# A change to a kernel

A Trainium2 kernel in raw Bass. Each change is traced through the code before it is run; then its result is given, and at the end why.

## The inputs

From the reference program:

~~~python
D_MODEL = 2048
BATCH = 1
SEQ = 256
DEPTH = 1
N_MEM = 256
D_MIX = 2 * D_MODEL
D_SSD = D_MIX // 2
D_SC = D_MIX - D_SSD
SSD_HEADDIM = 64
SSD_HEADS = D_SSD // SSD_HEADDIM
SSD_GROUPS = 4
SSD_STATE = 128
SSD_CONV = 4
SSD_CHUNK = 256
D_XBC = D_SSD + 2 * SSD_GROUPS * SSD_STATE
DT_MIN = 1e-3
DT_MAX = 1e-1
SC_CONV = 3
SC_GROUPS = 16
XA_HEADS = 4
XA_HEADDIM = 128
D_XA = XA_HEADS * XA_HEADDIM
D_FF = ((8 * D_MODEL + 3 * 256 - 1) // (3 * 256)) * 256
NORM_EPS = 1e-5
D_IN_PROJ = D_SSD + D_XBC + SSD_HEADS + 3 * D_SC
IN_SPLITS = [D_SSD,
             D_SSD + D_XBC,
             D_SSD + D_XBC + SSD_HEADS,
             D_SSD + D_XBC + SSD_HEADS + D_SC,
             D_SSD + D_XBC + SSD_HEADS + 2 * D_SC]
D_MIX_2 = D_MODEL
D_POOL = D_MIX_2 // 4
D_HYENA = 3 * D_MIX_2 // 8
D_GMLP = D_MIX_2 - D_POOL - D_HYENA
POOL_WINDOWS = (2, 4, 8, 16)
N_POOL_GROUPS = len(POOL_WINDOWS)
POOL_GROUP_DIM = D_POOL // N_POOL_GROUPS
HYENA_GROUP_DIM = 128
CHUNK = 128
def setup_inputs(seed=0):
    out = dict(first_inputs(seed))
    for name, value in second_inputs(seed + 1).items():
        if name != "x":
            out[name + "_2"] = value
    return out
def setup_inputs(seed=0):
    import zlib
    import numpy as np
    out = dict(_drawn_inputs(seed))
    spreads = {}
    factors = {'ssd_conv_b': 3.171,
     'd_skip': 6.956,
     'ssd_norm': 4.543,
     'sc_norm': 4.616,
     'mem_norm': 8.0,
     'norm_xa': 8.0,
     'norm_ffn': 4.46,
     'pool_b_2': 6.734,
     'hy_short_b_2': 8.0,
     'hy_filt_freq1_2': 8.0,
     'hy_filt_freq2_2': 23.059,
     'gm_ln_g_2': 3.082,
     'gm_ln_b_2': 8.0,
     'ffn_conv_b_2': 5.179,
     'norm_ffn_2': 3.046}
    for name, (base, spread) in spreads.items():
        noise = np.random.default_rng([zlib.crc32(name.encode()), seed]).standard_normal(out[name].shape)
        drawn = base * np.exp(spread * noise) if base else spread * noise
        out[name] = __import__('jax').numpy.asarray(drawn.astype(out[name].dtype))
    for name, factor in factors.items():
        out[name] = (out[name] * factor).astype(out[name].dtype)
    return out
~~~

## The kernel

This version passes the check below. Parts that the changes do not touch are left out, as marked.

~~~python
import concourse.bass as bass
from concourse import mybir
F32 = mybir.dt.float32
F32R = mybir.dt.float32r
ALU = mybir.AluOpType
ACT = mybir.ActivationFunctionType
AX = mybir.AxisListType
D = 2048
FT = 44
UN = 1024
NRAW = 4
NW = 4
AHEAD = 3
SC = 128.0 ** -0.5
PARAMS = [
    ("norm_mix", 16), ("conv_w", 96), ("conv_b", 24), ("ssd_norm", 16), ("d_skip", 16),
    ("sc_w", 48), ("sc_norm", 16), ("mem_norm", 16), ("norm_xa", 16), ("norm_ffn", 16),
    ("norm_final", 16), ("norm_mix_2", 16), ("pool_b", 4), ("pool_scale", 4), ("hy_w", 54),
    ("hy_b", 18), ("hy_skip", 6), ("norm_ffn_2", 16), ("fc_w", 264), ("fc_b", 88),
    ("dt_bias", 1), ("a_log", 1), ("f_b1", 1), ("f_fr1", 1), ("f_b2", 1),
    ("f_fr2", 1), ("rcnt", 64),
]
POFF = {}
_o = 0
for _n, _c in PARAMS:
    POFF[_n] = _o
    _o += _c
NPAR = _o
MAP = {}
_o = 0
for _n, _c in [("hT", 4096), ("X1", 8192), ("XG", 8192), ("raw", NRAW * UN), ("wh", NW * UN), ("wl", NW * UN),
               ("par", NPAR), ("ident", 128), ("ones", 128), ("gg", 16), ("T", 13 * 256), ("R", 6 * 264), ("RS", 512),
               ("A", 13824)]:
    MAP[_n] = _o
    _o += (_c + 7) // 8 * 8
NWORDS = _o
class Col:
    def __init__(self, n, kind, i, src, c, groups, X, w, kn, ph, pair):
        self.n, self.kind, self.i, self.src, self.c = n, kind, i, src, c
        self.groups, self.X, self.w, self.kn, self.ph = groups, X, w, kn, ph
        self.pair = n % 2 if pair is None else pair
        self.before = self.behind = None
class Waits:
    def __init__(self, e):
        self.e, self.passed = e, {}
    def wait_ge(self, sem, n):
        if self.passed.get(id(sem), 0) < n:
            self.e.wait_ge(sem, n)
            self.passed[id(sem)] = n
EVAC = ("k", "u", "c", "b", "bc", "xs", "z", "q", "gate", "up", "hv", "hx1", "hx0", "pool", "gu")
CONV = {"c": 3, "bc": 4, "xs": 4, "hv": 3, "hx1": 3, "hx0": 3, "gate2": 3, "up2": 3}
PATTERN = {2: "CCCCCCCC", 3: "CCSCSCSC"}
NG = 9
NS = 4
def columns():
    cols, units = [], []
    def add(kind, i, src, c, groups, X, ph, w=256, kn=4, pair=None, run=True):
        col = Col(len(cols), kind, i, src, c, list(groups), X, w, kn, ph, pair)
        col.before = ([None] + [d for d in cols if d.pair == col.pair])[-1]
        cols.append(col)
        if run:
            units.extend((col, g) for g in col.groups)
        return col
    side = [add("u", 0, "w_sc", 0, range(4), "1", 0, run=False), add("c", 0, "w_sc", 16, range(4), "1", 0, run=False),
            add("b", 0, "w_sc", 8, range(4), "1", 0, pair=2, run=False)]
    units.extend((col, g) for g in range(4) for col in side)
    for j in range(1, 8):
        add("u", j, "w_sc", j, range(4), "1", 0)
        add("c", j, "w_sc", 16 + j, range(4), "1", 0)
        add("b", j, "w_sc", 8 + j, range(4), "1", 0)
        if j == 1:
            add("dt", 0, "w_dt", 0, range(2), "1", 0, w=128, kn=8)
    for c in range(4):
        add("bc", c, "w_zx", 16 + c, range(4), "1", 0)
    for g in range(4):
        for c in range(2):
            add("xs", 2 * g + c, "w_zx", 8 + 2 * g + c, range(4), "1", 0)
        for c in range(2):
            add("z", 2 * g + c, "w_zx", 2 * g + c, range(4), "1", 0)
        if g == 1:
            for c in range(8):
                add("r", c, "w_osc", c, (0, 1), "S", 0)
    for c in range(8):
        add("r", c, "w_osc", c, (2, 3), "S", 0)
    for c in range(8):
        add("r", c, "w_ossd", c, (0, 1), "Y", 0)
    for c in range(8):
        add("rn", c, "w_ossd", c, (2, 3), "Y", 1)
        if c % 4 == 3:
            add("k", c // 4, "w_k", c // 4, range(4), "M", 0)
    for c in range(2):
        add("q", c, "w_q", c, range(4), "1", 1)
    add("v", 0, "w_v", 0, range(8), "M", 0, w=512, kn=2)
    wo = [add("rn", c, "w_o", c, (0,), "O", 2, pair=2 + (c + 1) % 2 if c else None, run=False) for c in range(8)]
    side = [add("gate", 0, "w_gate", 0, range(4), "1", 2, run=False), add("up", 0, "w_up", 0, range(4), "1", 2, run=False)]
    units.extend((col, 0) for col in wo[0:4])
    for g in range(4):
        units.extend((col, g) for col in side)
        if g < 2:
            units.extend((col, 0) for col in wo[4 + 2 * g:6 + 2 * g])
    chunks = [range(8 * c, 8 * c + 8) for c in range(4)] + [range(32, 36), range(36, 44)]
    def group(q, ph):
        col = add("G", q, "w_gu", q - 2, (), "1", ph, w=512, pair=4, run=False)
        pattern = PATTERN.get(q, "SCSCSCSC")
        summed = iter(range(pattern.count("S")))
        plain = iter(range(pattern.count("S"), 8))
        for kind in pattern:
            if kind == "S":
                j = next(summed)
                units.extend((col, (part, j)) for part in "bacd")
            else:
                j = next(plain)
                units.extend((col, ("C", k)) for k in (2 * j, 2 * j + 1))
        return col
    def ffn1(ph, wg, wu, wd, after):
        for p in range(1, 4):
            add("gate", p, wg, p, range(4), "1", ph)
            add("up", p, wu, p, range(4), "1", ph)
        for q in range(2, 2 + NG):
            col = group(q, ph)
            if q in (2, 10):
                continue
            for c in range(8) if q == 3 else range(0, 4) if q % 2 == 0 else range(4, 8):
                add("r", c, wd, c, [k // 4 for k in chunks[q // 2 - 1][::4]], "F0", ph, pair=c % 2).behind = col
        for c in range(8):
            add("r", c, wd, c, (8,), "F0", ph, pair=c % 2).behind = col
        for c in range(8):
            add("rn", c, wd, c, (9, 10), "F0", after)
    def ffn2(ph, wg, wu, wd, after):
        done = 0
        for p in range(FT // 2):
            add("gate", 22 + p, wg, p, range(4), "1", ph)
            add("up", 22 + p, wu, p, range(4), "1", ph)
            while done < 4 and chunks[done][-1] < 2 * p:
                turned("o", chunks[done], wd, ph)
                done += 1
        turned("o", chunks[4], wd, ph)
        turned("on", chunks[5], wd, after)
    def turned(kind, chunk, wd, ph):
        for c in range(4):
            add(kind, c, wd, c, [k // 2 for k in chunk[::2]], "F1", ph, w=512, kn=2, pair=c if c > 1 else None)
    ffn1(2, "w_gate", "w_up", "w_down", 3)
    for kind, base, n in (("hv", 8, 3), ("hx1", 5, 3), ("gv", 14, 0), ("hx0", 2, 3), ("pool", 0, 2), ("gu", 11, 3)):
        for c in range(n):
            add(kind, c, "w_in_2", base + c, range(4), "1", 3)
        if kind == "gv":
            add("gv", 0, "w_gv0", 0, range(8), "1", 3, w=512, kn=2)
            add("gv", 1, "w_gv1", 0, range(4), "1", 3)
    for c in range(8):
        add("r", c, "w_out_2", c, (0, 1), "Z", 3)
    for c in range(8):
        add("rn", c, "w_out_2", c, (2, 3), "Z", 4)
    ffn2(4, "w_gate_2", "w_val_2", "w_down_2", 5)
    for col in cols:
        mine = [u for u, (c, g) in enumerate(units) if c is col]
        col.first, col.last = mine[0], mine[-1]
    return cols, units
COLS, UNITS = columns()
NU = len(UNITS)
def part(u):
    c, g = UNITS[u]
    return g[0] if c.kind == "G" else None
def loads():
    what, slot, free, nth = [], {}, [], {}
    for u, (c, g) in enumerate(UNITS):
        n = len(what)
        if part(u) == "b":
            q = len(nth) // 4
            what += [(c.src, c.c, 2 * g[1]), (c.src, c.c, 2 * g[1] + 1)]
            assert n % NRAW < NRAW - 1
            slot.update({u: n + 1, u + 1: n, u + 2: n, u + 3: n})
            nth.update({v: q for v in range(u, u + 4)})
            free += [(u + 1, 3 * q + 1), (u + 1, 3 * q + 3)]
        elif part(u) in (None, "C"):
            what.append((c.src, c.c, g[1] if c.kind == "G" else g))
            slot[u] = n
            free.append((u, 0))
    return what, slot, free, nth
LOADS, SLOT, FREE, NTH = loads()
GROUPS = [c for c in COLS if c.kind == "G"]
def jobs(u):
    c, (what, j) = UNITS[u]
    if what == "C":
        return [("P2", (j, 0), 1), ("P4", (j, 1), 1), ("P3", (j, 0), 0), ("P8", (j, 1), 0)]
    return {"b": [("P3", ("S", 3), 0), ("P2", (2 * j + 1, 0), 1)],
            "a": [("P1", (2 * j, 0), 0)],
            "c": [("P5", ("S", 0), 0), ("P7", ("S", 2), 1)],
            "d": [("P6", ("S", 1), 0), ("P4", (2 * j + 1, 1), 1)]}[what]
ENDS = {}
for _u in range(NU):
    if UNITS[_u][0].kind == "G":
        for _key, _, _ in jobs(_u):
            _c = UNITS[_u][0].i
            ENDS[_c, _key] = (ENDS.get((_c, _key), (_u,))[0], _u)
def of(kind):
    return [c for c in COLS if c.kind == kind]
def convs(col):
    return CONV.get(col.kind + "2" if col.kind in ("gate", "up") and col.ph == 4 else col.kind, 0)
def tables():
    ev = cv = rt = rd = 0
    EV, CV, RT, RD, prev = {}, {}, {}, {}, {}
    last = {}
    taken = {}
    for c in COLS:
        if c.kind in EVAC:
            ev += 2
        if convs(c):
            cv += 2 * (convs(c) - 1)
        if c.kind == "r":
            rt += 2
            rd += 2
        if c.kind == "rn":
            rd += 2 if c.src == "w_o" else 4
        if c.kind in ("o", "on") and c.c < 2:
            rd += 2
        EV[c.n], CV[c.n], RT[c.n], RD[c.n] = ev, cv, rt, rd
        for what, has in (("EV", c.kind in EVAC or c.kind == "r" or (c.kind == "rn" and c.ph == 3)), ("R", convs(c)),
                          ("S", c.kind in ("c", "b", "bc", "xs", "gate", "up", "hx1", "pool", "gu") or (c.kind == "rn" and c.i))):
            if has:
                prev[what, c.n] = last.get((what, c.n % 2))
                last[what, c.n % 2] = c
        if c.kind in ("r", "rn"):
            for i in range(2):
                prev["h", c.n, i] = taken.get(2 * c.c + i)
                taken[2 * c.c + i] = c if c.kind == "r" else None
    return EV, CV, RT, RD, prev
EVN, CVN, RTN, RDN, PREV = tables()
U_OSC = [[c for c in COLS if c.src == "w_osc"][7].last, [c for c in COLS if c.src == "w_osc"][-1].last]
U_OSSD = [c for c in COLS if c.src == "w_ossd"][-1].last
U_X1 = [max(c.last for c in COLS if c.X == "1" and c.ph == ph) for ph in range(5)]
U_O = [c for c in COLS if c.src == "w_o"][-1].last
U_V = of("v")[0].last
U_O0 = [c for c in COLS if c.src == "w_o"][0].first
U_DOWN = [[c for c in COLS if c.src == w] for w in ("w_down", "w_down_2")]
U_SUM = {c.i: max([u for u in range(c.first, c.last) if part(u) == "d"], default=None) for c in GROUPS}
U_OUT2 = [c for c in COLS if c.src == "w_out_2"][-1].last
SSD0 = {}
def slot_reader(f, kt):
    if kt < 16:
        return U_O if f == 0 else U_OUT2
    return [c for c in U_DOWN[f] if c.groups[0] * c.kn <= kt - 16 < (c.groups[-1] + 1) * c.kn][-1].last
def schedule():
    at = {}
    def put(s, piece, i):
        at.setdefault(s, []).append((piece, i))
    for k in range(4):
        put(-1, "split0", k)
        put(-1, "xgain", k)
    for k in range(4, 8):
        put(-1, "split0", k)
    for u, step in enumerate((0, 1, 2, 3, 3)):
        put(step, "split", u + 2)
    for step in range(4, NU - 3):
        put(step, "split", step + 3)
    for u in range(NU):
        if part(u) == "b":
            put(u - 3, "tc", u)
            put(u - 2, "td", u)
    for j in range(NS):
        s = GROUPS[0].first + 7 + 2 * j
        if j:
            put(s, "sb2", j - 1)
        put(s, "sb0", j)
        put(s + 1, "sb1", j)
        if j == NS - 1:
            put(s + 2, "sb2", j)
    for c in GROUPS:
        e = c.last
        if not U_SUM[c.i]:
            put(e + 1, "gsilu1", c)
            put(e + 1, "gprod", c)
            put(e + 3, "gtr", c)
            put(e + 4, "gsplit", c)
            continue
        put(U_SUM[c.i] + 1, "gsum0", c)
        put(U_SUM[c.i] + 2, "gsum1", c)
        put(e + 1, "gsum2", c)
        put(e + 2, "gsum3", c)
        put(e + 2, "gsilu1", c)
        put(e + 3, "gprod", c)
        put(e + 4, "gtr", c)
        put(e + 5, "gsplit", c)
    for k, step in enumerate((0, 0, 1, 1, 3, 3, 4, 4, 5, 6, 6, 7)):
        put(step, "xgain", 4 + k)
    for p, step in enumerate((2, 2, 3, 4, 5, 5, 6, 7)):
        put(step, "nsq", (0, p))
    put(8, "nadd", 0)
    put(9, "nmm", 0)
    def root(step, ni, d=(0, 1, 1, 2)):
        put(step, "nfin", ni)
        put(step + d[0], "nroot", ni)
        put(step + d[1], "nfinb", ni)
        put(step + d[2], "nbc", ni)
        put(step + d[3], "ntr", ni)
        put(step + d[3] + 1, "nrs", ni)
    root(10, 0)
    for st in range(2):
        put(40 + st, "tload", st)
        put(47 + 2 * st, "tsq", st)
    root(50, 1, (1, 2, 3, 5))
    s = of("z")[-1].last
    for j, d in ((0, 18), (3, 19), (1, 25), (2, 27)):
        put(s + d, "mload", j)
    for p, d in enumerate((21, 22, 24, 25, 33, 35, 37, 39)):
        put(s + d, "mgain", 2 * p)
        put(s + d + 1, "mgainl", 2 * p)
    for c in COLS:
        e = c.last
        es = max(e + 1, {"u": 13, "c": 13, "b": 14, "hv": U_DOWN[0][-1].last + 8}.get(c.kind, 0))
        if c.kind in ("gate", "up"):
            es = max(es, U_O + 7 if c.ph == 2 else U_OUT2 + 7)
        if c.kind in EVAC:
            put(e + 1, "ev", c)
            put(es, "evs", c)
        if c.kind == "v":
            put(e, "vcopy", 0)
            put(e + 1, "vcopy", 1)
        if c.kind == "dt":
            for n, d in enumerate((2, 7, 8, 12, 14, 18, 19)):
                put(e + d, "dt%d" % n, c)
            put(e + 16, "acsw", 0)
        if c.kind == "c":
            put(es + 1, "cmul", c)
            put(es + 2, "conv", c)
        if c.kind == "b":
            put(es + 1, "bmul", c)
            put(es + 2, "bsq", c)
            put(es + 3, "bsql", c)
            put(es + 5, "bmm", c)
            put(es + 6, "brs", c)
            put(es + 7, "brsa", c)
            put(es + (10 if c.i == 7 else 9), "brs2", c)
            put(es + (14 if c.i == 7 else 11), "bsplit", c)
        if c.kind in ("bc", "xs"):
            put(e + 2, "conv", c)
            put(e + 3, "silu", c)
        if c.kind == "bc" and c.i == 3:
            for g in range(4):
                put(e + 5, "cbm", g)
                put(e + 6 + g // 2, "cbv", g)
        if c.kind == "z":
            put(e + 2, "zsilu", c)
            if c.i % 2:
                for q in range(4):
                    j, n = 2 * c.i - 2 + q, 8 if c.i < 7 else 6
                    b = e + 3 + n * (q // 2)
                    SSD0[j] = b
                    put(b - 6 + q % 2, "ssdl", j)
                    put(b, "ssd0", j)
                    put(b + 1 + q % 2, "ssd1", j)
                    put(b + 2 + 2 * (q % 2), "ssd2", j)
                    put(b + n, "ssd3", j)
                    put(b + n + 1, "ssd4", j)
                    put(b + n + 2, "ssd5", j)
                    put(b + n + 3, "ssd6", j)
                b = e + (16 if c.i < 7 else 12)
                g = c.i // 2
                gs = {0: (0,), 1: (1,), 2: (), 3: (2, 3)}[g]
                for g in gs:
                    put(b + 8, "sn0", g)
                    put(b + 10, "sn1", g)
                    put(b + 11, "sn1b", g)
                    put(b + 12, "snb", g)
                    put(b + 13, "snt", g)
                    put(b + 14, "snc", g)
                for m in range(2 * len(gs)):
                    s = max(b + 15, U_OSC[gs[0] // 2] + 1) + m
                    put(s, "sn2", (gs[m // 2], m % 2))
                    put(s + 1, "sn2h", (gs[m // 2], m % 2))
                    put(s + 2, "sn2l", (gs[m // 2], m % 2))
        if c.kind == "r":
            put(e + 1, "res", c)
        if c.kind == "rn":
            put(e + 1, "resn", c)
            d = 1 if c.i == 7 else 2
            put(e + d, "gain", c)
            ni = c.ph + 1
            put(e + d, "nsq", (ni, c.i))
            if c.ph == 3:
                put(e + d, "nsq2", c.i)
            if c.i == 7:
                if c.ph == 3:
                    put(e + 2, "nadd2", 0)
                    put(e + 3, "nmm2", 0)
                put(e + 2, "nadd", ni)
                put(e + 3, "nmm", ni)
                root(e + 4, ni, (0, 1, 1, 3 if ni == 4 else 2))
                if c.src == "w_out_2":
                    for q in range(4):
                        put(e + 14 + 8 * (q // 2), "htr", q)
                    for q in range(2):
                        for st in range(2):
                            put(e + 15 + 2 * q + st, "hev", (q, st))
                    put(e + 16, "gload", 0)
                if c.ph == 3:
                    put(e + 5, "nfin2", 0)
                    put(e + 6, "nfin2b", 0)
                    put(e + 6, "nbc2", 0)
                    put(e + 7, "ntr2", 0)
                    put(e + 8, "nrs2", 0)
# ... lines 401 to 456 left out
        if c.kind == "hv" and c.i == 0:
            put(c.first, "bload", 0)
        if c.kind == "hx1":
            put(e + 3, "zmul", c)
# ... lines 461 to 484 left out
                put(b + 10 + n, "gm", n)
        if c.kind == "pool":
            if c.i == 0:
                for n in range(3):
                    put(c.first + (13, 17, 25)[n], "hout", n)
                    put(c.first + (14, 18, 26)[n], "houth", n)
            for i in range(2):
                put(e + 2 + i, "pool0", 2 * c.i + i)
                put(e + 5 + i, "pool1", 2 * c.i + i)
                put(e + 6 + i, "pool2", 2 * c.i + i)
        if c.kind == "gu":
            put(e + 2, "ugelu", c)
            put(e + 3, "umul", c)
            put(e + 4, "umulh", c)
    for step in at:
        at[step].sort(key=lambda p: (p[0] not in ("ev", "res", "resn", "ores", "vcopy", "vgelu", "nrs", "nrs2") and p != ("nadd", 0)) + (p[0] == "ssd3"))
    return at
ONE = [(k, 0, m) for k in range(8) for m in range(2)]
EVEN = [(k, i, m) for k in range(4) for i in range(2) for m in range(2)]
HEAD = ([(k, i, m) for m in range(2) for k in range(2) for i in range(2)] + [(2, i, m) for m in range(2) for i in range(2)] +
        EVEN[12:])
TWOS = [(k, i, m) for k in range(4) for m in range(2) for i in range(2)]
OTHER = {"nmm", "nmm2", "ntr", "ntr2", "snt", "bmm", "dt5", "cbm", "ssd0", "ssd3", "sn0", "fz1m", "fz2m", "fhm", "fkm", "ztm", "zfm", "zim",
         "gmm", "pool1", "att0", "att3", "htr", "gtr"}
def unit_orders():
    broken = {s + 1: {piece for piece, i in PLAN[s]} & OTHER for s in STEPS if s >= 0}
    starts = sorted({0, *(s for s, other in broken.items() if other and s < NU),
                     *(u for u in range(1, NU) if UNITS[u - 1][0].src in ("w_v", "w_o", "w_down_2", "w_gv1", "w_gu") and
                       UNITS[u][0].src != UNITS[u - 1][0].src)})
    order = []
    for a, b in zip(starts, starts[1:] + [NU]):
        if broken.get(a, set()) - {"bmm", "fhm"}:
            order += [TWOS if q == 0 else HEAD if q % 4 == 1 else EVEN for q in range(b - a)]
        else:
            order += [HEAD if q % 4 == 0 else EVEN for q in range(b - a)]
    order[0] = EVEN
    return order
PLAN = schedule()
STEPS = sorted(PLAN)
ORDER = unit_orders()
XCH = ((0, 1), (1, 2), (2, 4), (4, 8), (8, 12), (12, 16))
def halves(u):
    return 4 * u + 4 if u < 2 else u + 7
def program(nc, T_):
    guards = []
    def sem(name):
        g = nc.semaphore(name)
        guards.append(g)
        return g.__enter__()
    BASE = (nc.sbuf_base + 31) // 32 * 32
    slab = nc.sbuf_tensor("slab", [128, NWORDS + 8], F32)
    slab.__enter__()
    def at(name, words, dt=F32, base=None):
        return nc.alloc_sbuf_tensor_at(name, [128, words], dt, offset=4 * MAP[base or name] + BASE)
    hT = at("hT", 4096)
    X1 = at("X1", 8192, F32R)
    XG = at("XG", 8192, F32R)
    Gf = at("Gf", 8192, F32, base="XG")
    raw = at("raw", NRAW * UN)
    wh = at("wh", NW * UN, F32R)
    wl = at("wl", NW * UN, F32R)
    par = at("par", NPAR)
    ident = at("ident", 128)
    ones = at("ones", 128)
    gg = at("gg", 16)
    Tt = at("T", 13 * 256)
    Rt = at("R", 6 * 264)
    RS = at("RS", 512)
    A = at("A", 13824)
    XM = at("XM", 13824, F32R, base="A")
    pguards = [nc.psum_tensor(f"ps{i}", [128, 512], F32) for i in range(8)]
    banks = [g.__enter__() for g in pguards]
    d_raw = [sem(f"d_raw{i}") for i in range(NRAW)]
    d_x = [sem(f"d_x{i}") for i in range(len(XCH))]
    d_part = [sem(f"d_part{i}") for i in range(4)]
    d_par0, d_par, d_ident, d_mask, d_f1, d_f2, d_b2 = (sem("d_" + n) for n in ("par0", "par", "ident", "mask", "f1", "f2", "b2"))
    d_out = [sem(f"d_out{i}") for i in range(3)]
    hi, lo, mm, mm0, mmv = sem("hi"), sem("lo"), sem("mm"), sem("mm0"), sem("mmv")
    evA, evD, evS, cvA, cvV = (sem(n) for n in ("evA", "evD", "evS", "cvA", "cvV"))
    rA, rD, rP = sem("rA"), sem("rD"), sem("rP")
    mh, ml, x1h, x1l = sem("mh"), sem("ml"), sem("x1h"), sem("x1l")
    bsh, bsl, yh, yl, oh, ol, ph, pl, poh, pol, hoh, hol, guh, gul = (sem(n) for n in (
        "bsh", "bsl", "yh", "yl", "oh", "ol", "ph", "pl", "poh", "pol", "hoh", "hol", "guh", "gul"))
    sq, acc, fold, nmm, nsq, nv = (sem(n) for n in ("sq", "acc", "fold", "nmm", "nsq", "nv"))
    sq2, acc2, fold2, nmm2, fA, fv, hA, hP = (sem(n) for n in ("sq2", "acc2", "fold2", "nmm2", "fA", "fv", "hA", "hP"))
    s_ones, s_pad, s_gg, vc = (sem(n) for n in ("ones", "pad", "gg", "vc"))
    d_tok, tsq, nbc, ntr, nrs = [sem(f"d_tok{i}") for i in range(2)], sem("tsq"), sem("nbc"), sem("ntr"), sem("nrs")
    snb, snt, snc = (sem(n) for n in ("snb", "snt", "snc"))
    cG, bG, bsq, bsqV, gn, brA, br = (sem(n) for n in ("cG", "bG", "bsq", "bsqV", "gn", "brA", "br"))
    dtA, dtV, dtP, xbc, cb, cbv, zs = (sem(n) for n in ("dtA", "dtV", "dtP", "xbc", "cb", "cbv", "zs"))
    d_acs, d_bb = sem("d_acs"), [sem(f"d_bb{i}") for i in range(3)]
    sT, sx, sR, sE, sMg, sMv, sY, s4, s5, sS, s6 = (sem(n) for n in (
        "sT", "sx", "sR", "sE", "sMg", "sMv", "sY", "s4", "s5", "sS", "s6"))
    snm, snA, snv, yv = (sem(n) for n in ("snm", "snA", "snv", "yv"))
    qk, sm, dv, ex, pt, ptc, pv = (sem(n) for n in ("qk", "sm", "dv", "ex", "pt", "ptc", "pv"))
    gs, pr = sem("gs"), sem("pr")
    fP, fV, fl, fsA, fsV = sem("fP"), sem("fV"), sem("fl"), sem("fsA"), sem("fsV")
    zm, zP, zA, zfP, zfA, zfV, zkV, zkG, ziP, ziV, hoV = (sem(n) for n in (
        "zm", "zP", "zA", "zfP", "zfA", "zfV", "zkV", "zkG", "ziP", "ziV", "hoV"))
    vg_s, lnV, lnA, lnG, gP, gV, ug, um = (sem(n) for n in ("vg", "lnV", "lnA", "lnG", "gP", "gV", "ug", "um"))
    pV, pP, p2V = (sem(n) for n in ("pV", "pP", "p2V"))
    htP, htA, og, outA, outV = (sem(n) for n in ("htP", "htA", "og", "outA", "outV"))
    tS, gE, gD, gT, sbA, sbV = ex, sm, dv, qk, pt, ptc
    TS, GE, GD, GT, SBA, SBV = 8, 16, 16, 4, 4, 4
    def gE0(c):
        return GE + sum(3 if U_SUM[d.i] else 2 for d in GROUPS[:c.i - 2])
    def gD0(c):
        return GD + sum(10 if U_SUM[d.i] else 2 for d in GROUPS[:c.i - 2])
    def P(name, i=0, p=128):
        return par[0:p, POFF[name] + i:POFF[name] + i + 1]
    def a_(off, n, p=128):
        return A[0:p, off:off + n]
    def tile(i, n=1):
        return Tt[:, 256 * i:256 * (i + n)]
    def EVb(c, i=0, n=1):
        return tile(2 * (c.n % 2) + i, n)
    def Sb(c, i=0, n=1):
        return tile(4 + 2 * (c.n % 2) + i, n)
    def Rb(c, i):
        k = 2 * (c.n % 2) + i
        return Rt[:, 264 * k:264 * k + 264]
    def hp(q, st):
        return hT[:, 1024 * q + 512 * st:1024 * q + 512 * st + 512]
    def ocol(a, st, n=1):
        return vT[:, 160 + a + st:160 + a + st + n]
    gfin = lambda q: a_(4096 + 512 * q, 512)
    def bank(c, i):
        return banks[2 * c.pair + i]
    def dx(k):
        return d_x[[k < b for a, b in XCH].index(True)]
    def hk(k, n=1):
        return hT[:, k * 256:(k + n) * 256]
    def Xhi(X, k):
        return X[:, k * 512:k * 512 + 256]
    def Xlo(X, k):
        return X[:, k * 512 + 256:k * 512 + 512]
    def rsb(ni):
        i = (ni + 1) % 2
        return RS[:, 256 * i:256 * i + 256]
    gU, gV_, gW, gX = (tile(4 + 2 * i, 2) for i in range(4))
    Tc, Td = a_(7680, 1024), a_(8704, 1024)
    Sx = lambda j: XM[:, 3584 + 1024 * j:4608 + 1024 * j]
    F2 = lambda k: XG[:, 512 * (k % 16):512 * (k % 16) + 1024].rearrange("p (k n) -> p k n", k=2)
    def gbank(c, key):
        if c.i == 2:
            gate, up = [d for d in COLS if d.kind in ("gate", "up") and d.ph == 2][-2:]
            return {"P2": bank(gate, 0), "P4": bank(gate, 1), "P3": bank(up, 0), "P8": bank(up, 1)}[key]
        return banks[{"P1": 0, "P6": 1, "P5": 2, "P7": 3, "P2": 4, "P3": 5, "P4": 6, "P8": 7}[key]]
    def tbank(c, m):
        return banks[m if c.i == 2 else 4 + m]
    def source(u):
        r, what = SLOT[u] % NRAW, part(u)
        if what == "c":
            return Tc
        if what == "d":
            return Td
        return raw[:, r * UN + (512 if what == "a" else 0):(r + 1) * UN]
    def parted(ring, u):
        b = u % NW
        return ring[:, b * UN:b * UN + (512 if part(u) == "a" else UN)]
    memT = a_(8192, 4096)
    tok = lambda st: a_(4096 + 2048 * st, 2048)
    MORD = (0, 1, 2, 3, 12, 13, 14, 15, 4, 5, 6, 7, 8, 9, 10, 11)
    kT = lambda i: a_(12288 + 256 * i, 256)
    vv = lambda mt: Gf[:, 2048 + 512 * mt:2560 + 512 * mt]
    VC = of("v")[0]
    Uo, Co, Vo = ([a_(o + 256 * i, 256) for i in range(2)] for o in (12288, 12800, 13312))
    V2 = a_(13312, 512)
    gsh, gsl, onesr = XM[:, 0:512], XM[:, 512:1024], XM[:, 1024:1152]
    gsq, gv_, gu_, gy_ = (a_(2048 + 512 * i, 512) for i in range(4))
    XS = lambda j: a_(2048 + 256 * (j % 8), 256)
    ZS = lambda j: a_(4096 + 256 * (j % 8), 256)
    BT = lambda g: a_(6144 + 256 * g, 256)
    CT = lambda g: a_(7168 + 256 * g, 256)
    cbm = lambda g: a_(8192 + 384 * g, 384)
    mask = a_(9728, 384)
    dtb = [a_(10112 + 256 * i, 256, 32) for i in range(8)]
    acs = dtb[7]
    dcol = a_(12160, 128)
    Dd = lambda q: a_((10112, 12288)[q], 768)
    Mm = lambda q: a_((10880, 13056)[q], 768)
    xdt = lambda q: a_((11648, 6144)[q], 256)
    bb = lambda q: a_(6400 + 512 * q, 512)
    acs_dram = nc.dram_tensor("acs_rows", (16, 512), F32).ap()
    sacc = lambda g: tile(8 + g % 2)
    srs = lambda g: Rt[:, 264 * (4 + g % 2) + 3:264 * (4 + g % 2) + 259]
    vT = tile(12)
    qT = lambda hd: Gf[:, 3072 + 256 * hd:3328 + 256 * hd]
    Pp = lambda hd: Gf[:, 4096 + 512 * hd:4608 + 512 * hd]
    PT = lambda hd: Gf[:, 6144 + 512 * hd:6656 + 512 * hd]
    st_ = lambda hd, st, i: a_(13312 + 16 * hd + 8 * st + i, 1)
    KS = a_(0, 3072).rearrange("p (m c) -> p m c", m=4)
    Fm, IF = a_(3072, 512), a_(3584, 512)
    dec, w3, hf = a_(5888, 1536), a_(7424, 1536), a_(8960, 3072)
    feat, w1, w2 = a_(12032, 256, 33), a_(12288, 64, 33), a_(12352, 128, 64)
    fz, fk_, fz2 = a_(12480, 256, 64), a_(12736, 256), a_(12992, 256)
    w3h, w3l, fzs = XM[:, 4096:5632], XM[:, 7424:8960], XM[:, 13248:13504]
    fmh, fml = XM[:, 13312:13824], XM[:, 3072:3584]
    fsh = lambda st, q: XM[:, (4096, 7424)[q] + 768 * st:(4096, 7424)[q] + 768 * st + 768]
    fsl = lambda st, q: XM[:, 5888 + 768 * st:6656 + 768 * st] if q == 0 else XM[:, 8960 + 1536 * st:9728 + 1536 * st]
    zth, ztl = XG[:, 2048:3584], XM[:, 8960:10496]
    zT = lambda e_: a_(5888 + 256 * e_, 256)
    x0 = lambda e_: a_(7424 + 256 * e_, 256)
    vg = lambda e_: a_(8960 + 256 * e_, 256)
    ws, bs, wp = a_(10496, 768), a_(11264, 768), a_(12032, 512)
    ce, cones = a_(12544, 280), a_(12832, 256)
    gain2, zt, vt = Gf[:, 0:1536], Gf[:, 2048:3584], Gf[:, 6656:8192]
    zf = [v.rearrange("p (m c) -> p m c", m=4) for v in (Gf[:, 5120:6656], a_(4096, 1536))]
    zd = lambda h2, q: zt[:, 768 * q + 384 * h2:768 * q + 384 * h2 + 384]
    zta, ztb, ztc = (Gf[:, 3584 + 384 * i:3584 + 384 * i + 384] for i in range(3))
    def norm_of(c):
        return 1 if c.kind == "k" else c.ph + 1 if c.ph else 0
    def kt_in(kt):
        return kt if kt < 8 else kt - 36
    def pl_in(kt):
        if kt < 8:
            return kt
        return 2 * (kt // 4) + kt % 4 // 2 + 4 if kt < FT else kt - FT + 8 + 2 * NG
    def ev_done(c):
        if c.kind == "r":
            return rP, RTN[c.n]
        if c.kind == "rn":
            return (acc2, c.i) if c.i < 7 else (nmm2, 1)
        return evD, EVN[c.n]
    def s_done(c):
        n = 2 * c.i + 2
        if c.kind == "rn":
            return (acc, 7 * c.ph + c.i) if c.i < 7 else (nmm, c.ph + 1)
        return {"c": (cG, n), "b": (bG, n), "bc": (xbc, n), "xs": (xbc, n + 8), "gate": (pr, kt_in(n - 1) + 1), "up": (pl, pl_in(n - 1) + 1),
                "hx1": (zm, n), "pool": (pV, 7 * n), "gu": (gul, n)}[c.kind]
    def xtile(c, k):
        if c.X == "M":
            return XM, k, ml, MORD.index(k) + 1
        if c.X == "1":
            return X1, k, x1l, 16 * c.ph + k + 1
        if c.X == "S":
            return XG, k, bsl, k + 1
        if c.X == "Y":
            return XG, k, yl, k + 1
        if c.X == "O":
            return XG, k, ol, k + 1
        if c.X == "Z":
            return (XG, k, *((pol, k + 1) if k < 4 else (hol, k - 3) if k < 10 else (gul, k - 9)))
        return XG, k % 16, pl, pl_in(FT * int(c.X[1]) + k) + 1
    def ev_out(c, i):
        if c.kind == "k":
            return kT(2 * c.i + i)
        if c.kind == "u":
            return Uo[i]
        if c.kind == "z":
            return ZS(2 * c.i + i)
        if c.kind == "q":
            return qT(2 * c.i + i)
        if c.kind != "c" and convs(c):
            return Rb(c, i)[:, 3:259]
        return Sb(c, i)
    def conv_out(c, i):
        if c.kind == "c":
            return Co[i]
        if c.kind == "hv":
            return zT(2 * c.i + i)
        if c.kind == "hx0":
            return x0(2 * c.i + i)
        return Sb(c, i)
    def conv_of(c, i):
        n = 2 * c.i + i
        return {"c": (1, "sc_w", 16, n, None), "bc": (0, "conv_w", 24, 16 + n, "conv_b"), "xs": (0, "conv_w", 24, n, "conv_b"),
                "hv": (2, "hy_w", 18, 12 + n, "hy_b"), "hx1": (2, "hy_w", 18, 6 + n, "hy_b"), "hx0": (2, "hy_w", 18, n, "hy_b"),
                "gate": (2, "fc_w", 88, n - 44, "fc_b"), "up": (2, "fc_w", 88, n, "fc_b")}[c.kind]
    def col_of(ni, a, n=2):
        return vT[:, 64 + 8 * ni + a:64 + 8 * ni + a + n]
    def col2(a):
        return vT[:, 112 + a:114 + a]
    def cols_sn(g, a):
        return vT[:, 120 + 8 * g + a:122 + 8 * g + a]
    def sbank(g):
        return banks[7 if g == 3 else 6]
    def sn_at(g, n):
        if g < 2:
            return 5 * g + n
        return 9 + g if n == 1 else 11 + 4 * (g - 2) + n
    def nbank(ni):
        return banks[4 if ni in (2, 4, 5) else 6]
    def spread(ni):
        return tile(8 if ni == 0 else 10 if ni == 1 else 9)
    def norm_gain(ph, k):
        if ph == 3:
            return gg[:, k:k + 1]
        return P({1: "norm_xa", 2: "norm_ffn", 4: "norm_ffn_2"}[ph], k)
    def sq_of(ni, p, c):
        if p == 0:
            return tile(8, 2)
        return Sb(c, 0, 2) if c else tile(4 + 2 * (p % 2), 2)
    def no(ni):
        return ni - (ni > 1)
    RN = {c.ph + 1: [d for d in COLS if d.kind == "rn" and d.ph == c.ph] for c in of("rn")}
    MEAN = 1.0 / D
    EPS = [1e-5, 1e-5, 1e-5, 1e-5, 1e-5, 1e-6, 1e-6]
    def sync(e):
        w = Waits(e)
        def load(n):
            src, a, b = LOADS[n]
            r = n % NRAW
            if n >= NRAW:
                u, t = FREE[n - NRAW]
                w.wait_ge(lo, halves(u))
                if t:
                    w.wait_ge(tS, TS + t)
            e.dma_start(raw[:, r * UN:(r + 1) * UN], T_[src][a, b]).then_inc(d_raw[r], 16)
        def loadx(n):
            a, b = XCH[n]
            e.dma_start(hT[:, 256 * a:256 * b], T_["xT"][:, 256 * a:256 * b]).then_inc(d_x[n], 16)
# ... lines 797 to 859 left out
    def tensor(e):
# ... lines 861 to 864 left out
        def group(u):
            c, (what, j) = UNITS[u]
            w.wait_ge(lo, halves(u))
            o = (u % NW) * UN
            for key, (k, h), half in jobs(u):
                b = gbank(c, key)[:, :]
                first, last = ENDS[c.i, key]
                if u == first:
                    if c.i == 2:
                        w.wait_ge(evD, EVN[GROUPS[0].n - (1 if key in ("P3", "P8") else 2)])
                    elif c.i == 3:
                        if key in ("P2", "P3", "P4", "P8"):
                            w.wait_ge(fV, 35)
                            w.wait_ge(fl, 6)
                        else:
                            w.wait_ge(pl, 10)
                    elif key in ("P2", "P3", "P4", "P8"):
                        w.wait_ge(gD, gD0(c) - (2 if U_SUM[c.i - 1] else 0))
                        w.wait_ge(pl, 8 + 2 * (c.i - 2))
                    else:
                        pair = 0 if key in ("P1", "P6") else 1
                        w.wait_ge(rD, RDN[[d for d in COLS if d.kind == "r" and d.n < c.n and d.pair == pair][-1].n])
                if k == "S":
                    w.wait_ge(sbV, SBV + 5 * j + 5)
                    xh, xl = (Sx(j)[:, p + 128 * h:p + 128 * h + 128] for p in (0, 512))
                else:
                    w.wait_ge(x1l, 16 * c.ph + k + 1)
                    xh, xl = (X1[:, 512 * k + p + 128 * h:512 * k + p + 128 * h + 128] for p in (0, 256))
                W1, W2 = (ring[:, o + 512 * half:o + 512 * half + 512] for ring in (wh, wl))
                e.matmul(b, xh, W1, start=u == first, stop=False)
                e.matmul(b, xh, W2, start=False, stop=False)
                t = e.matmul(b, xl, W1, start=False, stop=u == last)
            t.then_inc(mm, 1)
        def unit(u, tiles=range(8), halves_=(0, 1)):
            c, g = UNITS[u]
            if c.kind == "G":
                return group(u)
            if u == c.first and c.behind and U_SUM[c.behind.i]:
                w.wait_ge(gE, gE0(c.behind) + 1)
                w.wait_ge(gD, gD0(c.behind) + (4 if c.pair else 1))
            if u == c.first and c.src == "w_o" and c.i in (1, 2):
                w.wait_ge(ol, 2 * c.i)
            elif u == c.first and c.before:
                p = c.before
                if p.kind == "v":
# ... lines 910 to 921 left out
            if u > 1:
                w.wait_ge(lo, halves(u))
            st, sp = u == c.first, u == c.last
            if c.src == "w_gv1":
                for kk in range(c.kn):
# ... lines 927 to 978 left out
        def values(i, mt):
            w.wait_ge(ptc, i + 1)
            w.wait_ge(vc, mt + 1)
            t = e.matmul(banks[4 + i][:, 0:256], vv(mt)[:, 128 * i:128 * i + 128], PT(i)[:, 256 * mt:256 * mt + 256],
                         start=(mt == 0), stop=(mt == 1))
            if mt:
                t.then_inc(pv, 1)
        def turn(dst, src, n=128, p=128):
            return e.transpose(dst, src, ident[0:p, 0:p])
# ... lines 988 to 1220 left out
    def scalar(e):
        w = Waits(e)
        def copy(out, in_, scale=1.0):
            return e.activation(out, in_, ACT.Copy, scale=scale)
# ... lines 1225 to 1230 left out
        for s in STEPS:
            for piece, i in PLAN[s]:
# ... lines 1233 to 1510 left out
                if piece == "sb0":
# ... lines 1512 to 1516 left out
                    for n in range(2):
                        w.wait_ge(x1l, 16 * 2 + 2 * i + n + 1)
                        copy(Tc[:, 256 * n:256 * n + 256], hk(2 * i + n), P("norm_ffn", 2 * i + n)).then_inc(sbA, 1)
                if piece == "sb2":
                    w.wait_ge(sbV, SBV + 5 * i + 4)
                    copy(Sx(i)[:, 0:512], Tc[:, 512:1024]).then_inc(sbA, 1)
                if piece == "gsum0":
                    w.wait_ge(mm, U_SUM[i.i] + 1)
# ... lines 1525 to 1615 left out
    def vector(e):
        w = Waits(e)
        def tt(out, a, b, op):
            return e.tensor_tensor(out, a, b, op)
        def ts(out, a, s1, s2, op0, op1=None):
            return e.tensor_scalar(out, a, s1, s2, op0, op1) if op1 is not None else e.tensor_scalar(out, a, s1, s2, op0)
        def stt(out, a, s1, b, op0, op1):
            return e.scalar_tensor_tensor(out, a, s1, b, op0, op1)
        for s in STEPS:
            for piece, i in PLAN[s]:
# ... lines 1626 to 1632 left out
                if piece == "tc":
                    q, n = NTH[i], SLOT[i + 1]
                    r = n % NRAW * UN
                    for m in (n, n + 1):
                        w.wait_ge(d_raw[m % NRAW], 16 * (m // NRAW + (m % NRAW > 0)))
                    w.wait_ge(sbA, SBA + 3 * NS)
                    w.wait_ge(sbV, SBV + 5 * NS)
                    if q:
                        w.wait_ge(lo, halves([u for u in NTH if NTH[u] == q - 1][2]))
                        w.wait_ge(tS, TS + 3 * q)
                    a, b = (v.rearrange("p (k n) -> p k n", k=2) for v in (Tc, raw[:, r + 512:r + 1536]))
                    tt(a, b, raw[:, r:r + 512].unsqueeze(1).to_broadcast([128, 2, 512]), ALU.subtract).then_inc(tS, 1)
                if piece == "td":
                    q, r = NTH[i], SLOT[i] % NRAW * UN
                    w.wait_ge(tS, TS + 3 * q + 1)
                    if q:
                        w.wait_ge(lo, halves([u for u in NTH if NTH[u] == q - 1][3]))
                    tt(Td[:, 0:512], raw[:, r:r + 512], Tc[:, 0:512], ALU.add).then_inc(tS, 1)
                    w.wait_ge(tS, TS + 3 * q + 2)
                    tt(Td[:, 512:1024], raw[:, r + 512:r + 1024], Td[:, 0:512], ALU.subtract).then_inc(tS, 1)
                if piece == "sb1":
                    A11, A21, A12, A22 = (Tc[:, 128 * n:128 * n + 128] for n in range(4))
                    S1, S2, S3, S4 = (Tc[:, 512 + 128 * n:640 + 128 * n] for n in range(4))
                    w.wait_ge(sbA, SBA + 3 * i + 2)
                    w.wait_ge(sbV, SBV + 5 * i)
# ... lines 1658 to 1663 left out
                if piece == "sb2":
                    w.wait_ge(sbA, SBA + 3 * i + 3)
                    tt(Sx(i)[:, 512:1024], Tc[:, 512:1024], Sx(i)[:, 0:512].bitcast(F32), ALU.subtract).then_inc(sbV, 1)
                if piece == "gsum0":
                    d = gD0(i)
# ... lines 1669 to 1815 left out
                if piece == "res":
                    c = i
                    for n in range(2):
# ... lines 1819 to 1829 left out
                        else:
                            if c.ph == 2:
                                w.wait_ge(sbA, SBA + 3 * NS)
                            w.wait_ge(x1l, 16 * c.ph + k + 1)
                            w.wait_ge(sq, 8 * c.ph + k // 2 + 1)
# ... lines 1835 to 2240 left out
        def add(out, a, b, op=ALU.add):
            return e.tensor_tensor(out, a, b, op)
# ... lines 2243 to 2323 left out
def kernel(**inputs):
# ... lines 2325 to 2329 left out
    I = {k: np.asarray(v) for k, v in inputs.items()}
    def pack(w, n=256, k=4):
        r, c = w.shape
        return np.ascontiguousarray(w.reshape(r // (128 * k), k, 128, c // n, n).transpose(3, 0, 2, 1, 4)).reshape(
            c // n, r // (128 * k), 128, k * n)
    def cols(v):
        return v.reshape(-1, 128).T
    def taps(w):
        return w.reshape(-1, 128).T
    def pad(v):
        o = np.zeros((128, 1), f)
        o[:v.shape[0], 0] = v
        return o
# ... lines 2343 to 2366 left out
    def fm(x):
        return np.ascontiguousarray(x.T.reshape(-1, 128, 256).transpose(1, 0, 2)).reshape(128, -1)
# ... lines 2369 to 2378 left out
    P = {
# ... lines 2380 to 2388 left out
        "f_b2": pad(np.tile(I["hy_filt_b2_2"][0], 2)), "f_fr2": pad(np.tile(I["hy_filt_freq2_2"][0], 2)),
# ... lines 2390 to 2398 left out
    E, O = ang[0:128], ang[128:256]
    def rows(m, k):
        return np.ascontiguousarray(m.astype(f).reshape(k, 128, -1).transpose(1, 0, 2)).reshape(128, -1)
# ... lines 2402 to 2410 left out
    arr["f_w2"] = np.tile(arr["f_w2"], (1, 2))
# ... lines 2412 to 2417 left out
    T_ = {k: nc.dram_tensor(f"in_{k}", v.shape, mybir.dt.from_np(v.dtype), kind="ExternalInput").ap() for k, v in arr.items()}
    T_["out"] = nc.dram_tensor("out_0", (128, 4096), F32, kind="ExternalOutput").ap()
# ... lines 2420 to 2424 left out
~~~

## The check

Each version is built for the chip and then run in the instruction-level simulator with its race detector on. The run must end, and the outputs must be finite and agree with the reference within bounds. A version can fail by a data race, a semaphore race, a deadlock, NaN or inf, wrong values, a read of memory that it has not written, or a refusal by the build. The simulator fills memory that was never written with NaN and refuses most reads of bytes that still belong to an earlier tile.

## Change 1, to the kernel above

~~~diff
--- before.py
+++ after.py
@@ -49,9 +49,9 @@
             self.passed[id(sem)] = n
 EVAC = ("k", "u", "c", "b", "bc", "xs", "z", "q", "gate", "up", "hv", "hx1", "hx0", "pool", "gu")
 CONV = {"c": 3, "bc": 4, "xs": 4, "hv": 3, "hx1": 3, "hx0": 3, "gate2": 3, "up2": 3}
-PATTERN = {2: "CCCCCCCC", 3: "CCSCSCSC"}
+PATTERN = {2: "CCCCCCCC", 3: "CCSSCSSC"}
 NG = 9
-NS = 4
+NS = 5
 def columns():
     cols, units = [], []
     def add(kind, i, src, c, groups, X, ph, w=256, kn=4, pair=None, run=True):
@@ -101,7 +101,7 @@
     chunks = [range(8 * c, 8 * c + 8) for c in range(4)] + [range(32, 36), range(36, 44)]
     def group(q, ph):
         col = add("G", q, "w_gu", q - 2, (), "1", ph, w=512, pair=4, run=False)
-        pattern = PATTERN.get(q, "SCSCSCSC")
+        pattern = PATTERN.get(q, "SCSSCSSC")
         summed = iter(range(pattern.count("S")))
         plain = iter(range(pattern.count("S"), 8))
         for kind in pattern:
@@ -622,7 +622,7 @@
         i = (ni + 1) % 2
         return RS[:, 256 * i:256 * i + 256]
     gU, gV_, gW, gX = (tile(4 + 2 * i, 2) for i in range(4))
-    Tc, Td = a_(7680, 1024), a_(8704, 1024)
+    Tc, Td = a_(8704, 1024), a_(9728, 1024)
     Sx = lambda j: XM[:, 3584 + 1024 * j:4608 + 1024 * j]
     F2 = lambda k: XG[:, 512 * (k % 16):512 * (k % 16) + 1024].rearrange("p (k n) -> p k n", k=2)
     def gbank(c, key):
~~~

### Trace

1. The diff, in order.
 - `PATTERN[3]` goes from CCSCSCSC to CCSSCSSC. This touches units, loads, `SLOT`, `FREE`, `NTH` and steps.
 - `NS` goes from 4 to 5. This touches the sb0/sb1/sb2 steps, semaphores `sbA` and `sbV`, and `Sx(4)`.
 - The default group pattern becomes SCSSCSSC.
 - `Tc` moves to words 8704..9728 and `Td` to 9728..10752 of `A`.

2. Pattern of group q=3. It now has S=4 and C=4, where it had 3 and 5. `summed` gives j=0..3 and `plain` gives j=4..7, so C units cover k=8..15 and S units cover k=0..7. All 16 k-tiles are used once. For the default, S=5 and C=3: S covers k=0..9 and C covers k=10..15. The coverage is complete.

3. Raw ring. An S makes two loads at its "b" unit, and a C makes one load in each of two units. Every letter thus still adds two loads, the load numbers at group starts are unchanged, and n keeps its parity at each S. Does `assert n % NRAW < NRAW - 1` still hold? The groups start at even load numbers (306 for q=2, 322 for q=3, and every column between the groups adds two), so n%4 stays 0 or 2 at each S. The assert holds.

4. Adjacent S units. Let b be at u and the next b at u+4. The next `tc` is at step u+1 and waits for `lo` of the c unit u+2, whose split is put at step u-1. The next `td` is at step u+2 and waits for `lo` of u+3, split at step u. Both splits lie in earlier steps, so reuse of `Tc` and `Td` is ordered by `halves(...)` without a cycle.

5. Space. `Sx(4)` is words 7680..8704, ending exactly where the new `Tc` starts. `Td` ends at 10752, inside the 13824 words of `A`. No allocation grows.

6. Other owners of the moved words. Filter buffers `hf` (8960..12032) and `fsl` (up to 11264) overlap. The guard at the start of "sb0" is left out (lines 1512 to 1516), so this is not settled. `ws` (10496..11264) is loaded by "bload" at `c.first` of hv, and now overlaps the tail of `Td`. Its waits are left out, though it stands at least 24 units after the last group. `x0` (7424..8960) now overlaps `Sx(4)`. It is written from hx0 matmuls, which TensorE starts and completes after the group's, as the Trainium skill on TensorE says of MATMUL program order.

7. `NS = 5` against the steps. Let U0 = `GROUPS[0].first`. Group q=2 is CCCCCCCC, 16 units U0..U0+15. For q=2, `if q in (2, 10): continue` adds no columns, so group q=3 starts at U0+16. Its two C take U0+16..U0+19, and the first "b" is U0+20. Then `put(u - 3, "tc", u)` gives step U0+17 and "td" gives U0+18.

8. The sb pieces use `s = GROUPS[0].first + 7 + 2 * j`. For j=0: sb0 at U0+7, sb1 at U0+8, and sb2 at U0+9 through the next j. For j=2: sb0 at U0+11, sb2 at U0+13. For j=4: sb0 at U0+15, sb1 at U0+16, and `put(s + 2, "sb2", j)` at U0+17. Before the change, the last sb2 was at U0+15, two steps ahead of "tc". Now both are in step U0+17.

9. Which comes first within U0+17? The loop that puts "tc" runs before the loop over `range(NS)`. The final sort gives key 1 to both, since neither is in the listed tuple nor "ssd3", and Python's sort is stable. So vector meets "tc" first.

10. Does "tc" need sb2(4)? It has `w.wait_ge(sbV, SBV + 5 * NS)`, which is 4+25=29. Per j, scalar's sb2 waits `SBV + 5 * i + 4`, and vector's sb2 issues the fifth: `tt(Sx(i)[:, 512:1024], ...).then_inc(sbV, 1)`. Tensor's `SBV + 5 * j + 5` agrees. After sb1(4), `sbV` is 4+20+4=28. The 29th comes only from vector's own sb2(4), queued behind "tc".

11. Could the other semaphore or engine release it? Scalar's sb2(4) needs 28 and can run, bringing `sbA` to `SBA + 15`. It does not touch `sbV`. The `Waits` cache drops only waits already passed, and 29 was not. Vector is strict FIFO in the Trainium skill's account of the engine queues, so sb2(4) cannot overtake the wait. The units from U0+21 on need splits that vector queues behind "tc", so nothing downstream helps.

12. Weighing. The possible overlaps of step 6 stay open behind unseen waits. The wait of vector on its own later increment is certain on every schedule: "tc" at U0+17 wants `sbV` 29 while it stands at 28. The forecast is a hang early in the first FFN, just before the first summed unit.

Verdict before the run: it deadlocks (chance of passing: 4 in 100).

### Result

The version deadlocked.

~~~text
DeadlockException: Deadlock detected!
simulate(): machine quiescent with 27 timeline(s) still parked — deadlock:
  core 0 I-19952: parked on SemWait { wait: SyncWait { sync_type: semaphore, id: 220, ant_name: Some("ptc"), wait_mode: sem_ge_imm, wait_value: Some(29), wait_reg: None }, receive_overhead_ns: 7 }
  core 0 I-25946: parked on SemWait { wait: SyncWait { sync_type: semaphore, id: 218, ant_name: Some("ex"), wait_mode: sem_ge_imm, wait_value: Some(9), wait_reg: None }, receive_overhead_ns: 4 }
  core 0 I-29373: parked on SemWait { wait: SyncWait { sync_type: semaphore, id: 135, ant_name: Some("rD"), wait_mode: sem_ge_imm, wait_value: Some(97), wait_reg: None }, receive_overhead_ns: 35 }
[cut]
~~~

## Trying a fix

Steps 8 to 11 found it: `ptc` is `sbV`, and 29 is `SBV + 5 * NS`. `ex` at 9 is `TS + 1`, the increment that the parked "tc" owes. The message is cut and names no engines. The repair must queue "sb2" before "tc"; reordering the loops moves no step.

~~~diff
--- before.py
+++ after.py
@@ -253,8 +253,4 @@
     for step in range(4, NU - 3):
         put(step, "split", step + 3)
-    for u in range(NU):
-        if part(u) == "b":
-            put(u - 3, "tc", u)
-            put(u - 2, "td", u)
     for j in range(NS):
         s = GROUPS[0].first + 7 + 2 * j
@@ -265,4 +261,8 @@
         if j == NS - 1:
             put(s + 2, "sb2", j)
+    for u in range(NU):
+        if part(u) == "b":
+            put(u - 3, "tc", u)
+            put(u - 2, "td", u)
     for c in GROUPS:
         e = c.last
~~~

The stable sort now puts "sb2" of j=4 ahead of the first "tc" in step U0+17. Scalar's copy needs `sbV` 28, which "sb1" supplies one step earlier; vector's subtraction then gives 29. No count or address changes. The risk left is a race hidden by the hang: `Td` now reaches words of `hf`, `fsl` and `ws`, and `Sx(4)` those of `x0`, behind left-out waits. Success is likelier than not. Chance of passing: 72 in 100.

The patched version passed the check.

The pass confirms the cure under the simulator; the patched version was not run on a chip. All of the change stays and no wait is added, but no step of slack separates the pieces: the order in U0+17 rests on which loop puts first. The sort key, as for "ssd3", could fix it too (not run). "`Td` now reaches words of `hf`, `fsl` and `ws`" is half new: the old `Td`, 8704..9728, already overlapped `hf` and `fsl`.

## Why change 1 failed

A wait on an in-order queue has to be met by increments that the same queue issues earlier or that another queue can still give. The Trainium skill's PSUM page calls the VectorE queue strict FIFO; the code's stable sort fixes the order within a step. With `NS = 4`, the last "sb2" stood two steps before the first "tc", so its increment was queued ahead of the wait. A chip would hang as well (not run).

The trace in hindsight. The forecast was right, by the right cause. Steps 8 to 10 decided it and hold on recounting.

Step 6 rested on left-out lines: the guards of "sb0" and of the "bload" transfer. The failing run settles neither. The patched version keeps the moved `Tc` and `Td` and the new `Sx(4)`, with every piece in its step, and passes, so the simulator reported no race there. That does not show what the left-out guards are, and says nothing about the chip.

To carry over. When a loop count such as `NS` grows and later pieces wait for its full total, recompute the step of its last piece: where the waiter is on the same in-order queue, that piece must lie in an earlier step, or in the same step ahead of the waiter as the stable sort leaves them.
